# A change to a kernel

A Trainium2 kernel in Tile. Each change is traced through the code before it is run; then its result is given, and at the end why.

## The inputs

From the reference program:

~~~python
D_MODEL = 1024
BATCH = 1
SEQ = 1024
DEPTH = 1
DEC_BATCH = 1
DEC_SEQ = 32
PAST_LEN = 512
CHUNK = 64
Q_BLOCK = 128
PLE_DIM = 256
EPS = 1e-6
A_HEADS = D_MODEL // 128
A_DIM = 64
A_VDIM = 2 * A_DIM
R_HEADS = D_MODEL // 128
R_DK = 64
R_DV = 128
ROPE_BASE = 10000.0
D_FF = -(-8 * D_MODEL // (3 * 256)) * 256
IN_WIDTHS = (
    A_HEADS * 2 * A_DIM,
    A_HEADS * 2 * A_DIM,
    A_HEADS * A_VDIM,
    R_HEADS * R_DK,
    R_HEADS * R_DK,
    R_HEADS * R_DV,
    R_HEADS * R_DV,
    D_MODEL,
    D_MODEL,
)
IN_WIDTH = sum(IN_WIDTHS)
kernel_name = "diffattn_retention_gated_stream_step"
_drawn_inputs = setup_inputs
def setup_inputs(seed: int = 0) -> dict:
    key = jax.random.key(seed)
    ks = jax.random.split(key, 24)
    f32 = jnp.float32
    def nrm(k, shape, s):
        return jax.random.normal(k, shape, f32) * s
    def gain(k, shape):
        return 1.0 + 0.02 * jax.random.normal(k, shape, f32)
    return {
        "x_prompt": nrm(ks[0], (BATCH, SEQ, D_MODEL), 1.0),
        "x_sample": nrm(ks[1], (DEC_BATCH, DEC_SEQ, D_MODEL), 1.0),
        "cache_attn_k": nrm(ks[2], (DEPTH, DEC_BATCH, PAST_LEN, A_HEADS, 2 * A_DIM), 1.0),
        "cache_attn_v": nrm(ks[3], (DEPTH, DEC_BATCH, PAST_LEN, A_HEADS, A_VDIM), 1.0),
        "state_ret": nrm(ks[4], (DEPTH, DEC_BATCH, R_HEADS, R_DK, R_DV), 0.5),
        "p_prompt": nrm(ks[5], (DEPTH, BATCH, SEQ, PLE_DIM), 1.0),
        "p_sample": nrm(ks[6], (DEPTH, DEC_BATCH, DEC_SEQ, PLE_DIM), 1.0),
        "w_in": nrm(ks[7], (DEPTH, D_MODEL, IN_WIDTH), D_MODEL ** -0.5),
        "g_mix_norm": gain(ks[8], (DEPTH, D_MODEL)),
        "g_q_norm": gain(ks[9], (DEPTH, A_DIM)),
        "g_k_norm": gain(ks[10], (DEPTH, A_DIM)),
        "lam_q": nrm(ks[11], (DEPTH, 2, A_DIM), 0.1),
        "lam_k": nrm(ks[12], (DEPTH, 2, A_DIM), 0.1),
        "g_sub_norm": gain(ks[13], (DEPTH, A_VDIM)),
        "g_ret_norm": gain(ks[14], (DEPTH, R_HEADS, R_DV)),
        "w_o": nrm(ks[15], (DEPTH, D_MODEL, D_MODEL), D_MODEL ** -0.5),
        "g_ffn_norm": gain(ks[16], (DEPTH, D_MODEL)),
        "w_ff_gate": nrm(ks[17], (DEPTH, D_MODEL, D_FF), D_MODEL ** -0.5),
        "w_ff_up": nrm(ks[18], (DEPTH, D_MODEL, D_FF), D_MODEL ** -0.5),
        "w_ff_down": nrm(ks[19], (DEPTH, D_FF, D_MODEL), D_FF ** -0.5),
        "g_ple_norm": gain(ks[20], (DEPTH, D_MODEL)),
        "w_ple": nrm(ks[21], (DEPTH, PLE_DIM, D_MODEL), PLE_DIM ** -0.5),
        "w_ple_gate": nrm(ks[22], (DEPTH, D_MODEL, D_MODEL), D_MODEL ** -0.5),
    }
def setup_inputs(seed=0):
    import zlib
    import numpy as np
    out = dict(_drawn_inputs(seed))
    spreads = {}
    factors = {'g_q_norm': 6.523,
     'lam_k': 8.0,
     'g_sub_norm': 6.88,
     'g_ret_norm': 8.0,
     'g_ffn_norm': 4.478,
     'g_ple_norm': 8.0}
    for name, (base, spread) in spreads.items():
        noise = np.random.default_rng([zlib.crc32(name.encode()), seed]).standard_normal(out[name].shape)
        drawn = base * np.exp(spread * noise) if base else spread * noise
        out[name] = __import__('jax').numpy.asarray(drawn.astype(out[name].dtype))
    for name, factor in factors.items():
        out[name] = (out[name] * factor).astype(out[name].dtype)
    return out
~~~

## The kernel

This version passes the check below. Parts that the changes do not touch are left out, as marked.

~~~python
import math
from contextlib import ExitStack
import numpy as np
import concourse.bass as bass
import concourse.bass_isa as bass_isa
import concourse.tile as tile
from concourse import mybir
from concourse._compat import with_exitstack
F32 = mybir.dt.float32
F16 = mybir.dt.float16
BF16 = mybir.dt.bfloat16
I32 = mybir.dt.int32
AF = mybir.ActivationFunctionType
ALU = mybir.AluOpType
AX = mybir.AxisListType
PSUM = bass.MemoryType.PSUM
ABSMAX = bass_isa.ReduceOp.absmax
P = 128
D = 1024
KD = D // P
T = 1056
TP = 1024
TS = 32
NT = 9
H = 8
FF = 2816
NF = FF // P
PAST = 512
CH = 352
NCH = 3
NW = 4
WIDTH = (352, 352, 176, 176)
START = (0, 352, 704, 880)
NS = 13
EPS = 1e-6
LAM_INIT = 0.8 - 0.6 * math.exp(-0.3 * 0)
NEG = -3.0e38
LAG = 4
NQ = 6
FAR = 4
MARGIN = 0.3
def _f(x):
    return float(x)
LAT = 0.13
def V(n, f=1.0, x=0.0):
    return {"V": 0.07 + x + f * n / 960.0}
def S(n, x=0.0):
    return {"S": 0.1 + x + n / 1200.0}
def G(n, x=0.0):
    return {"G": 0.15 + x + 0.0021 * n}
def M(us):
    return {"M": us}
def DM(mb):
    return {"D": mb * 2.9}
def X(us):
    return {"D": us}
def xbar(tiles):
    return 0.5 + 0.027 * tiles
def landed(tiles):
    return ("delay", 2.0 + 0.03 * tiles)
def either(*ds):
    out = {}
    for d in ds:
        out.update(d)
    return out
class Flow:
    def __init__(self, buffers):
        self.free = {e: 0.0 for e in "MVSGD"}
        self.buffers = {k: [0.0] * n for k, n in buffers.items()}
        self.waiting = {k: [] for k in buffers}
        self.events, self.sleepers = {}, {}
        self.ready, self.n, self.now = [], 0, 0.0
    def add(self, gen, prio=0, at=None):
        self.n += 1
        self._step([gen, prio, self.n, self.now if at is None else at, None, False], None)
# ... lines 76 to 142 left out
def iter_later(key, us):
    yield ("delay", us)
    yield ("put", key)
def drain(gen):
    spec = next(gen, None)
    while spec is not None:
        try:
            spec = gen.send(next(iter(spec)) if isinstance(spec, dict) else None)
        except StopIteration:
            return
# ... lines 153 to 179 left out
):
    nc = tc.nc
    DT = tc.tile_pool
# ... lines 183 to 185 left out
    pw_d = dram.tile([KD, P, T], F32, name="pw_d")
    x1_d = dram.tile([KD, P, T], F32, name="x1_d")
    mix_d = dram.tile([H, P, 2, T], F16, name="mix_d")
    a_d = dram.tile([NF - NS, P, 2, T], F16, name="a_d")
    def sm(n, tag, bufs=2, dt=F32):
        return small.tile([P, n], dt, tag=tag, name=tag, bufs=bufs)
    def p2of(out, src, n, tag, norm=False):
        c = sm(n, tag + "c")
        yield V(n)
        nc.vector.tensor_scalar(out=c, in0=src, scalar1=1e-6 if tag == "gn" else 1e-36 if norm else 1e-18,
                                scalar2=1e36 if norm else 1e18, op0=ALU.max, op1=ALU.min)
        yield V(n)
        if norm:
            nc.vector.tensor_scalar(out=out.bitcast(I32), in0=c.bitcast(I32), scalar1=1, scalar2=0x7F800000,
                                    op0=ALU.logical_shift_right, op1=ALU.bitwise_and)
            return
        nc.vector.tensor_scalar(out=out.bitcast(I32), in0=c.bitcast(I32), scalar1=0x7F800000,
                                scalar2=None, op0=ALU.bitwise_and)
    cst_sb = const.tile([P, 3, P], F32, name="cst_sb")
    id32 = cst_sb[:, 0, :]
# ... lines 206 to 208 left out
    neghalf = const.tile([P, 4], F32, name="neghalf")
    nc.vector.memset(neghalf, -0.5)
    gcol_sb = const.tile([P, 3, KD], F32, name="gcol_sb")
    gS = const.tile([P, 3, KD], F32, name="gS")
    gd = const.tile([P, 3], F32, name="gd")
    mixun = const.tile([P, H], F32, name="mixun")
# ... lines 215 to 217 left out
    def stage():
        return stg.tile([P, 2 * T], F32, tag="st", name="st")
    def wtile():
        return wpool.tile([P, 3 * NF * P], F16, tag="w", name="w")
    def spread_max(amax, n, tag, at_bank=None):
# ... lines 223 to 227 left out
        pt = pool.tile([P, 512], F32, tag=key, name="mt")
# ... lines 229 to 241 left out
    def weight_scale(amax, n, gi, tag, pool=True, norm=False, total=False, at_bank=None):
        p2 = sm(n, tag + "p2", 3)
        if total:
# ... lines 245 to 249 left out
            ps = psum.tile([P, 512], F32, tag=key, name="mt")[:, 0:1]
# ... lines 251 to 276 left out
    def weight_scale_now(amax, n, gi, tag):
        g = weight_scale(amax, n, gi, tag)
        try:
            while True:
                next(g)
        except StopIteration as e:
            return e.value
    pending = []
    def step():
        if pending:
            pending.pop(0)()
    def norm_steps(acc, dg, tag, split, late=0, W=CH):
        pending.extend([lambda: None] * late)
        B = W // 4
        box = []
        def first():
            ps = pss.tile([P, 512], F32, tag="ss", name="ss")
# ... lines 294 to 305 left out
        def second():
            ps, d = box
            nc.tensor.matmul(out=ps[:, 0:W], lhsT=ones32[0:B], rhs=d[0:B], start=True, stop=True)
            split(ps[:, 0:W])
        pending.extend((first, second))
    def split_x(g, xhi, xlo, xf, k, rs, gi):
        nc.vector.scalar_tensor_tensor(out=g, in0=xf, scalar=gS[:, gi, k:k + 1], in1=rs, op0=ALU.mult, op1=ALU.mult)
        nc.scalar.copy(xhi, g)
        eng = nc.gpsimd if k % 2 else nc.vector
        eng.tensor_tensor(out=xlo, in0=g, in1=xhi, op=ALU.subtract)
    def square_sum(pool, xf, k0, k1, acc, W=CH):
        for k in range(k0, k1):
            sq = acc if k == 0 else pool.tile([P, W], F32, tag="sq", name="sq")
            nc.scalar.activation(sq, xf(k), AF.Square)
            if k:
                nc.vector.tensor_tensor(out=acc, in0=acc, in1=sq, op=ALU.add)
    ENG = {"V": nc.vector, "S": nc.scalar, "G": nc.gpsimd}
    def copy(e, out, in_):
        (nc.scalar.copy if e == "S" else ENG[e].tensor_copy)(out, in_)
    at = [0]
    def load_block_steps(src, w, b, gi, tag, rowf, out, tail=False, due=None, late=None, hold=None):
        yield ("get", "st")
        st = stage()[:, 0:KD * 256].rearrange("p (k c) -> p k c", k=KD)
# ... lines 329 to 378 left out
    def split_block(w, b, st, s, sk, due=None):
# ... lines 380 to 401 left out
    def mm3(ps, wh, wl, ah, al, first, last):
        nc.tensor.matmul(out=ps, lhsT=wh, rhs=ah, start=first, stop=False)
        nc.tensor.matmul(out=ps, lhsT=wh, rhs=al, start=False, stop=False)
        nc.tensor.matmul(out=ps, lhsT=wl, rhs=ah, start=False, stop=last)
    def pair_tile():
        return wtile()[:, 0:KD * 1024].rearrange("p (k a c) -> p k a c", k=KD, a=2), [None, None]
    def load_pair(srcs, gi, tag, rowf=None):
        w, d = pair_tile()
        for b in range(2):
            drain(load_block_steps(srcs[b], w, b, gi, tag, rowf, d, True))
        return w, d
    with ExitStack() as pa:
        xh = xh_pool.tile([P, KD, 2, T], F16, tag="xh", name="xh")
        ca = pa.enter_context(DT(name="ca", bufs=1))
        xs = ca.tile([P, KD, 2 * TS], F16, name="xs")
        id16 = ca.tile([P, P], F16, name="id16")
        mrow = ca.tile([P, P], BF16, name="mrow")
        nc.vector.memset(mrow, 0.0)
        nc.vector.memset(mrow[0:1, 0:64], 1.0)
        mneg = ca.tile([P, 64], BF16, name="mneg")
        nc.vector.memset(mneg, 0.0)
        nc.vector.memset(mneg[0:1], NEG)
        dec_sb = ca.tile([P, H, 2], F32, name="dec_sb")
        gqk = ca.tile([P, 2, P], F32, name="gqk")
        qkp2 = ca.tile([P, 2], F32, name="qkp2")
        scs = ca.tile([P, 1], F32, name="scs")
        kun = ca.tile([P, 1], F32, name="kun")
        kbound = ca.tile([P, 1], F32, name="kbound")
        lam = ca.tile([P, 1], F32, name="lam")
        nlam = ca.tile([P, 1], F32, name="nlam")
        lsc = ca.tile([P, 1], F32, name="lsc")
        lun = ca.tile([P, 1], F32, name="lun")
        gsub = ca.tile([P, P], F32, name="gsub")
        mb_a = ca.tile([P, 1], F32, name="mb_a")
        hp = pa.enter_context(DT(name="hp", bufs=1))
        wk = pa.enter_context(DT(name="wk", bufs=2))
# ... lines 438 to 440 left out
        ps_o = pa.enter_context(DT(name="ps_o", bufs=3, space=PSUM))
        cs_sb = hp.tile([P, NT, 2, 32], F32, name="cs_sb")
        kT = hp.tile([P, 4, T], F16, name="kT")
        vh = hp.tile([P, NT, 2, P], F16, name="vh")
        oa = hp.tile([P, NQ, P], F32, name="oa")
        qk = hp.tile([P, NQ, P], F32, name="qk")
        qz = [hp.tile([P, P], F32, name="qz%d" % j) for j in range(2)]
        for j in range(2):
            nc.gpsimd.memset(qz[j][64:128], 0.0)
        S2 = hp.tile([P, 2, P], F32, name="S2")
        nc.gpsimd.memset(S2[64:128], 0.0)
        s02 = hp.tile([P, 2, P], F32, name="s02")
        suz = hp.tile([P, 4, P], F32, name="suz")
# ... lines 454 to 458 left out
        gsc = ca.tile([P, 3], F32, name="gsc")
# ... lines 460 to 476 left out
        def const_c():
            yield DM(0.2)
            nc.sync.dma_start(out=cst_sb, in_=cst)
            yield ("delay", 2.0)
            yield ("set", "id")
            yield ("wait", ("x", 0))
            yield V(P)
            nc.vector.tensor_copy(id16, id32)
        def const_g():
# ... lines 486 to 489 left out
            for j in range(2):
# ... lines 491 to 493 left out
                pt = ps_o.tile([P, 512], F32, tag="o", name="t")
# ... lines 495 to 499 left out
        def const_b():
# ... lines 501 to 503 left out
            rows_sb = wk.tile([P, 3, P], F32, tag="th", name="th").rearrange("p a c -> p (a c)")
            lam_sb = wk.tile([P, 2, P], F32, tag="z", name="z", bufs=3)
# ... lines 506 to 571 left out
        def norm_x(i):
            R = P if i < NT - 1 else TS
# ... lines 574 to 589 left out
            sq = pp_.tile([P, 1024], F32, tag="p", name="xsq")
# ... lines 591 to 605 left out
            for b in range(2):
                yield ("get", "o")
                yield M(0.45)
                pt = ps_o.tile([P, 512], F32, tag="o", name="t").rearrange("p (b c) -> p b c", b=4)[:, :, 0:R]
# ... lines 610 to 646 left out
        def fold(i, ps):
# ... lines 648 to 651 left out
            su = wk.tile([P, 4, TS], F32, tag="su", name="su", bufs=1)
# ... lines 653 to 661 left out
        def rms_small(ss, R, n, tag):
            yield G(0, 0.5 + 0.2 * n)
            r = sm(n, tag + "r", 6)
            nc.gpsimd.tensor_scalar(out=ss[0:R], in0=ss[0:R], scalar1=EPS, scalar2=None, op0=ALU.add)
            nc.gpsimd.tensor_tensor(out=r[0:R], in0=ss[0:R], in1=neghalf[0:R, 0:n], op=ALU.pow)
            return r
        def prep_head_a(h, w, e):
# ... lines 669 to 676 left out
            gr = hp.tile([P, P], F32, tag="grn", name="grn", bufs=2)
# ... lines 678 to 685 left out
        def cache_steps(h, dA, e):
# ... lines 687 to 697 left out
            sq = pp_.tile([P, 1024], F32, tag="p", name="csq").bitcast(BF16)
            for m, (n, src) in enumerate(((1024, st[:, 0:1024]), (512, st[:, 1024:1536]))):
                yield ("prio", 2 if due - at[0] > FAR else -2)
                yield S(n, 0.24)
                nc.scalar.activation(sq[:, 0:n], src, AF.Square, accum_out=am[:, m:m + 1])
            yield ("put", "p")
            yield ("get", "o")
            yield M(0.06)
            pt = ps_o.tile([P, 512], F32, tag="o", name="mt")[:, 0:2]
            nc.tensor.matmul(out=pt, lhsT=ones16, rhs=am.bitcast(BF16).rearrange("p (c t) -> p c t", t=2)[:, :, 1], start=True, stop=True)
            ar = sm(2, "car")
            yield V(1, 1.0, 0.3)
            nc.vector.tensor_tensor(out=ar[:, 0:1], in0=pt[:, 0:1], in1=kbound, op=ALU.max)
            dv = sm(1, "cdv")
            nc.vector.tensor_scalar(out=dv, in0=dA[1], scalar1=_f(2.0 ** 35), scalar2=None, op0=ALU.mult)
            nc.vector.scalar_tensor_tensor(out=ar[:, 1:2], in0=dv, scalar=dv, in1=pt[:, 1:2], op0=ALU.mult, op1=ALU.max)
            yield ("put", "o")
            p2 = sm(2, "cp2")
# ... lines 716 to 735 left out
            kcs = hp.tile([P, 4, PAST], F16, tag="kcs", name="kcs")
            vcs = hp.tile([P, 4, 2, P], F16, tag="vcs", name="vcs")
            for m in range(2):
                yield ("prio", 2 if due - at[0] > FAR else -2)
                yield S(512, 0.08)
                nc.scalar.activation(kcs[:, m], kc[:, m], AF.Copy, scale=s[:, 0:1])
                yield V(512, 1.0, 0.06)
                nc.vector.scalar_tensor_tensor(out=kcs[:, 2 + m], in0=kc[:, m], scalar=s[:, 0:1], in1=kcs[:, m],
                                               op0=ALU.mult, op1=ALU.subtract)
            yield S(512, 0.08)
            nc.scalar.activation(vcs[:, :, 0], vc, AF.Copy, scale=s[:, 1:2])
            yield V(512, 1.0, 0.06)
            nc.vector.scalar_tensor_tensor(out=vcs[:, :, 1], in0=vc, scalar=s[:, 1:2], in1=vcs[:, :, 0],
                                           op0=ALU.mult, op1=ALU.subtract)
            e.update(kcs=kcs, vcs=vcs, sc=sc, kre=kre, do_s=do_s, vsc=vsc)
            yield ("put", "st")
            yield ("set", ("cache", h))
        def attend(key, i, R, q4, sblocks, masked, vblocks, NK, sc_ap, do_ap):
            pm, Z = [], sm(2, "Z", 6)
            nm = sm(2, "nm", 6)
            nb = sm(2, "nb", 6)
            for ms in ((0, 1),) if NK <= 512 else ((0,), (1,)):
                yield ("get", "sc")
                yield M(len(ms) * (2 * NK / 2400.0 + 0.03))
                ps = ps_s.tile([P, 1024], F32, tag="sc", name="sc")
                for m in ms:
                    for b0, n, kts in sblocks:
                        o = ps[0:R, 512 * ms.index(m) + b0:512 * ms.index(m) + b0 + n]
                        nc.tensor.matmul(out=o, lhsT=q4[:, m, 0:R], rhs=kts[:, m], start=True, stop=False)
                        if masked and b0 + n == NK:
                            nc.tensor.matmul(out=o[:, n - 64:n], lhsT=mrow[:, 0:R], rhs=mneg, start=False, stop=False)
                        nc.tensor.matmul(out=o, lhsT=q4[:, m, 0:R], rhs=kts[:, 2 + m], start=False, stop=True)
                if m:
                    yield ("put", "q4")
                    yield ("set", ("s",) + key)
                yield V(NK * len(ms))
                mc = slice(ms[0], m + 1)
                pv = ps[0:R, 0:512 * len(ms)].rearrange("p (m c) -> p m c", m=len(ms))[:, :, 0:NK] if NK <= 512 else ps[0:R, 0:NK]
                nc.vector.tensor_reduce(out=nm[0:R, mc], in_=pv, axis=AX.X, op=ALU.max, negate=True)
                g = yield either(V(1, 1.0, 0.06), G(1, 0.2))
                ENG[g].tensor_scalar(out=nb[0:R, mc], in0=nm[0:R, mc], scalar1=sc_ap[0:R], scalar2=None, op0=ALU.mult)
                for m in ms:
                    yield ("get", "p")
                    yield S(NK, 0.14)
                    pt = pp_.tile([P, 1024], F32, tag="p", name="p")
                    if NK % P and not m:
                        nc.gpsimd.memset(pt[:, NK:NK + P - NK % P], 0.0)
                    p0 = 512 * ms.index(m)
                    nc.scalar.activation(pt[0:R, 0:NK], ps[0:R, p0:p0 + NK], AF.Exp, bias=nb[0:R, m:m + 1], scale=sc_ap[0:R],
                                         accum_out=Z[0:R, m:m + 1])
                    pm.append(pt)
                yield ("put", "sc")
            yield V(2)
# ... lines 789 to 792 left out
            nc.vector.scalar_tensor_tensor(out=cz[0:R], in0=rz[0:R, 1:2], scalar=nlam[0:R], in1=Z[0:R, 0:1],
                                           op0=ALU.mult, op1=ALU.mult)
            p0, p1 = pm[0][0:R, 0:NK], pm[1][0:R, 0:NK]
            yield V(NK, 1.0, 0.06)
            nc.vector.scalar_tensor_tensor(out=p0, in0=p1, scalar=cz[0:R], in1=p0, op0=ALU.mult, op1=ALU.add)
            yield ("put", "p")
            yield V(1)
            dz = sm(1, "dz", 6)
            nc.vector.tensor_tensor(out=dz[0:R], in0=rz[0:R, 0:1], in1=do_ap[0:R], op=ALU.mult)
            nb_ = len(vblocks)
            yield ("get", "aT")
            aT = wk.tile([P, 2, 8, P], F16, tag="aT", name="aT")
            for j0 in range(0, nb_, 4):
                js = range(j0, min(j0 + 4, nb_))
                yield ("get", "o")
                yield M(0.107 * len(js))
                pt = ps_o.tile([P, 512], F32, tag="o", name="t").rearrange("p (b c) -> p b c", b=4)
                for j in js:
                    n = vblocks[j][0]
                    nc.tensor.transpose(out=pt[0:n, j - j0, 0:R], in_=pm[0][0:R, j * P:j * P + n], identity=id32[0:R, 0:R])
                if js[-1] == nb_ - 1:
                    yield ("put", "p")
                n, nj = vblocks[js[-1]][0], len(js)
                hi = aT[0:n, 0, j0:j0 + nj, 0:R]
                g = yield either(S(nj * R, 0.05), V(nj * R, 1.0, 0.06))
                if g == "S":
                    nc.scalar.activation(hi, pt[0:n, 0:nj, 0:R], AF.Copy, scale=lsc[0:n])
                else:
                    nc.vector.tensor_scalar(out=hi, in0=pt[0:n, 0:nj, 0:R], scalar1=lsc[0:n], scalar2=None, op0=ALU.mult)
                yield V(nj * R, 1.0, 0.06)
                nc.vector.scalar_tensor_tensor(out=aT[0:n, 1, j0:j0 + nj, 0:R], in0=pt[0:n, 0:nj, 0:R], scalar=lsc[0:n], in1=hi,
                                               op0=ALU.mult, op1=ALU.subtract)
                yield ("put", "o")
            yield ("get", "o")
            yield M(0.165 * nb_)
            po = ps_o.tile([P, 512], F32, tag="o", name="po")[0:R, 0:P]
            for j in range(nb_):
                n, v_hi, v_lo = vblocks[j]
                nc.tensor.matmul(out=po, lhsT=aT[0:n, 0, j, 0:R], rhs=v_hi, start=(j == 0), stop=False)
                nc.tensor.matmul(out=po, lhsT=aT[0:n, 0, j, 0:R], rhs=v_lo, start=False, stop=False)
            for j in range(nb_):
                n, v_hi, v_lo = vblocks[j]
                nc.tensor.matmul(out=po, lhsT=aT[0:n, 1, j, 0:R], rhs=v_hi, start=False, stop=(j == nb_ - 1))
            yield ("put", "aT")
            yield ("set", ("av",) + key)
            u = key[0] * NT + i
# ... lines 839 to 842 left out
            of = wk.tile([P, P], F32, tag="of", name="of")
            nc.scalar.activation(of[0:R], po, AF.Copy, scale=dz[0:R])
            yield ("put", "o")
            yield S(P, 0.0)
            sq = wk.tile([P, P], F32, tag="sqj", name="sqj", bufs=1)
            ss = sm(1, "oss", 6)
            nc.scalar.activation(sq[0:R], of[0:R], AF.Square, scale=_f(P ** -0.5), accum_out=ss[0:R])
            r = yield from rms_small(ss, R, 1, "oa")
            yield V(P, 1.0, 0.06)
# ... lines 852 to 854 left out
        def rotary(h, i, R, zr):
# ... lines 856 to 859 left out
            ta = wk.tile([P, 2, 2, 32], F32, tag="ta", name="ta")
# ... lines 861 to 863 left out
            tb = wk.tile([P, 2, 2, 32], F32, tag="tb", name="tb")
            sinb = cs_sb[0:R, i, 1].unsqueeze(1).unsqueeze(1).broadcast_to([R, 2, 2, 32])
            nc.gpsimd.tensor_tensor(out=tb[0:R], in0=zrv[0:R], in1=sinb, op=ALU.mult)
            yield G(64)
            nc.gpsimd.tensor_tensor(out=qkv[0:R, :, 0], in0=ta[0:R, :, 0], in1=tb[0:R, :, 1], op=ALU.subtract)
            yield G(64)
            nc.gpsimd.tensor_tensor(out=qkv[0:R, :, 1], in0=ta[0:R, :, 1], in1=tb[0:R, :, 0], op=ALU.add)
        def values(h, i, R, ps, kv, zr, dA, e, buf, key):
            yield ("prio", -1)
            t0 = i * P
            yield S(P, 0.05)
            nc.scalar.activation(kv[0:R, 1], ps[0:R, 256:384], AF.Copy, scale=dA[1][0:R])
            if h and i < NT - 1:
                yield ("wait", ("av", h - 1, NT - 2))
            vs_ = _f(2.0 ** -20) if i < NT - 1 else e["vsc"][0:R]
            yield S(P)
            nc.scalar.activation(vh[0:R, i, 0], ps[0:R, 256:384], AF.Copy, scale=vs_)
            for b in range(2):
                yield S(64, 0.05)
                nc.scalar.activation(zr[0:R, 64 - 64 * b:128 - 64 * b], ps[0:R, 384 + 64 * b:448 + 64 * b], AF.Copy,
                                     scale=e["ddec"][0:R, b:b + 1])
            yield V(P)
            nc.vector.scalar_tensor_tensor(out=vh[0:R, i, 1], in0=ps[0:R, 256:384], scalar=vs_, in1=vh[0:R, i, 0],
                                           op0=ALU.mult, op1=ALU.subtract)
            yield ("put", buf)
            yield ("prio", 1)
# ... lines 890 to 893 left out
        def unit_a(h, i, ps, dA, e):
            R, RT = P, P if i < NT - 1 else TS
            t0 = i * P
            yield ("wait", ("pa", h))
            if i == NT - 1:
# ... lines 899 to 903 left out
            z = wk.tile([P, 2, P], F32, tag="z", name="z", bufs=3)
            nc.scalar.activation(z[0:R], ps[0:R, 0:256], AF.Copy, scale=dA[0][0:R])
            yield ("get", "kv")
            kv = wk.tile([P, 2, P], F32, tag="kv", name="kv", bufs=3)
# ... lines 908 to 910 left out
            zr = wk.tile([P, P], F32, tag="zr", name="zr")
# ... lines 912 to 916 left out
            sq = wk.tile([P, 4, 64], F32, tag="sqz", name="sqz")
            nc.scalar.activation(sq[0:R], zg[0:R], AF.Square, scale=0.125)
            yield V(256)
            ss = sm(4, "qss", 6)
            nc.vector.tensor_reduce(out=ss[0:R], in_=sq[0:R], axis=AX.X, op=ALU.add)
            yield ("put", "sqz")
            r = yield from rms_small(ss, R, 4, "qk")
            g = yield either(G(256), V(256))
            ENG[g].tensor_tensor(out=zg[0:R], in0=zg[0:R], in1=r[0:R].unsqueeze(2).broadcast_to([R, 4, 64]), op=ALU.mult)
            g = yield either(G(256), V(256))
            ENG[g].tensor_tensor(out=z[0:R], in0=z[0:R], in1=gqk[0:R], op=ALU.mult)
            yield ("wait", ("v", h, i))
            yield G(128)
            nc.gpsimd.tensor_tensor(out=kv[0:R, 0], in0=z[0:R, 1], in1=kun[0:R].broadcast_to([R, P]), op=ALU.mult)
            nc.sync.dma_start(out=kvo[h, t0:t0 + RT], in_=kv[0:RT])
            yield ("later", ("kv", 3.0))
            if i == NT - 1:
                yield V(P, 0.5)
                nc.vector.tensor_scalar(out=z[0:R, 1], in0=z[0:R, 1], scalar1=e["kre"][0:R], scalar2=None, op0=ALU.mult)
            yield ("get", "qst")
            yield S(384, 0.1)
            st = wk.tile([P, 6, 2, 64], F16, tag="qst", name="qst")
            zqk = z[0:R].rearrange("p a (m c) -> p a m c", m=2)
            sf = st[0:R].rearrange("p g a c -> p (g a) c")
            nc.scalar.copy(sf[:, 0:4:3], zqk[:, 0])
            nc.scalar.copy(st[0:R, 2:4], zqk[:, 1].unsqueeze(2).broadcast_to([R, 2, 2, 64]))
            yield V(384, 1.0, 0.07)
            nc.vector.tensor_tensor(out=sf[:, 1:3], in0=zqk[:, 0], in1=sf[:, 0:4:3], op=ALU.subtract)
            nc.vector.tensor_tensor(out=st[0:R, 4:6], in0=zqk[:, 1].unsqueeze(2).broadcast_to([R, 2, 2, 64]),
                                    in1=st[0:R, 2:4], op=ALU.subtract)
            yield ("put", "z")
            yield ("get", "o")
            yield M(0.336)
            pt = ps_o.tile([P, 1024], F16, tag="o", name="t")
            ptv = pt[:, 0:768].rearrange("p (g c) -> p g c", g=6)
            for g in range(6):
                nc.tensor.transpose(out=ptv[:, g, 0:R], in_=st[0:R, g].rearrange("p a c -> p (a c)"), identity=id16[0:R, 0:R])
            yield ("put", "qst")
            if h and i < NT - 1:
                yield ("wait", ("s", h - 1, NT - 2))
            g = yield either(V(512, 0.5), S(512, -0.09))
            copy(g, kT[:, :, t0:t0 + RT], ptv[:, 2:6, 0:RT])
            yield ("get", "q4")
            g = yield either(V(256, 0.5), S(256, -0.07))
            q4 = wk.tile([P, 2, P], F16, tag="q4", name="q4")
            copy(g, q4[:, :, 0:R], ptv[:, 0:2, 0:R])
            yield ("put", "o")
            if i < NT - 1:
                if i:
                    yield ("wait", ("k", h, i - 1))
                yield ("set", ("k", h, i))
                NK = t0 + P
                sblocks = [(b0, min(512, NK - b0), kT[:, :, b0:min(b0 + 512, NK)]) for b0 in range(0, NK, 512)]
                yield from attend((h, i), i, R, q4, sblocks, True, [(P, vh[:, j, 0], vh[:, j, 1]) for j in range(i + 1)],
                                  NK, scs, e["do_p"])
            else:
                sblocks = [(0, PAST, e["kcs"]), (PAST, TS, kT[:, :, t0:t0 + TS])]
                vblocks = [(P, e["vcs"][:, j, 0], e["vcs"][:, j, 1]) for j in range(4)]
                vblocks.append((P, vh[:, i, 0], vh[:, i, 1]))
                yield from attend((h, i), i, R, q4, sblocks, False, vblocks, PAST + TS, e["sc"], e["do_s"])
            yield ("put", "A")
            yield ("set", ("oa", h, i))
# ... lines 979 to 1012 left out
        def retention(h, i, R, vr, e, box):
# ... lines 1014 to 1016 left out
            pr = ps_o.tile([P, 512], F32, tag="o", name="pr")
            nc.tensor.transpose(out=pr[:, 0:P], in_=qk[:, (h * NT + i) % NQ], identity=id32)
            q0 = qz[(h * NT + i) % 2]
            g = yield either(V(128), S(128, -0.06))
            copy(g, q0[0:64], pr[64:128, 0:P])
            g = yield either(V(128), S(128, -0.06))
            qT = wk.tile([P, P], F32, tag="qT", name="qT")
            copy(g, qT, pr[:, 0:P])
            if h or i:
                yield ("wait", ("S",) + divmod(h * NT + i - 1, NT))
# ... lines 1027 to 1029 left out
            por = ps_o.tile([P, 512], F32, tag="o", name="por")[0:R, 0:P]
# ... lines 1031 to 1035 left out
            inn = wk.tile([P, P], F32, tag="inn", name="inn")
# ... lines 1037 to 1040 left out
            yield ("set", ("ret", h, i))
            gT = _f((1.0 - 2.0 ** (-5 - h)) ** (P if i < NT - 1 else TS))
            yield V(128)
            Sn = S2[:, (h * NT + i) % 2]
# ... lines 1045 to 1056 left out
        def unit_b(h, i, ps, dB, e):
            R, RT = P, P if i < NT - 1 else TS
            t0 = i * P
            yield ("wait", ("pb", h))
            hdB, smx = e["hdB"], e["smx"]
# ... lines 1062 to 1065 left out
            vr = wk.tile([P, P], F32, tag="vr", name="vr")
            nc.scalar.activation(vr[0:R], ps[0:R, 0:128], AF.Copy, scale=dB[0][0:R])
            yield ("get", "th")
            yield S(P, 0.05)
            th = wk.tile([P, 3, P], F32, tag="th", name="th")
            nc.scalar.activation(th[0:R, 0], ps[0:R, 128:256], AF.Tanh, scale=hdB[0:R, 0:1])
            yield S(256, 0.05)
            nc.scalar.activation(th[0:R, 1:3], ps[0:R, 256:512].rearrange("p (a c) -> p a c", a=2), AF.Tanh,
                                 scale=hdB[0:R, 1:2])
            yield V(P)
            gu = wk.tile([P, P], F32, tag="gu", name="gu")
# ... lines 1077 to 1085 left out
            sq = wk.tile([P, P], F32, tag="sqj", name="sqj", bufs=1)
            ss = sm(1, "rss", 6)
            nc.scalar.activation(sq[0:R], por, AF.Square, scale=_f(P ** -0.5), accum_out=ss[0:R])
            r = yield from rms_small(ss, R, 1, "or")
            yield V(P, 1.0, 0.06)
            of = wk.tile([P, P], F32, tag="orf", name="orf", bufs=3)
            nc.vector.scalar_tensor_tensor(out=of[0:R], in0=por, scalar=r[0:R], in1=e["gr"][0:R], op0=ALU.mult, op1=ALU.mult)
            yield ("put", "o")
            g = yield either(G(P), V(P))
            ENG[g].tensor_tensor(out=of[0:R], in0=gu[0:R], in1=of[0:R], op=ALU.mult)
            yield V(P)
# ... lines 1097 to 1099 left out
            mx = wk.tile([P, P], F32, tag="mx", name="mx", bufs=3)
# ... lines 1101 to 1107 left out
            ms = wk.tile([P, 2, P], F16, tag="ms", name="ms")
# ... lines 1109 to 1112 left out
            mt = hp.tile([P, 2, P], F16, tag="mixT", name="mixT", bufs=4)
# ... lines 1114 to 1123 left out
            def steps(b0, b1):
                if b0 == 0:
                    yield ("get", "w")
                    res.extend(pair_tile())
                    yield ("set", ("wt", ab, h))
                yield ("wait", ("wt", ab, h))
                for b in range(b0, b1):
                    yield from load_block_steps(win[h, 2 * ab + b], res[0], b, 0, "wAB"[1 + ab], None, res[1],
                                                due=h * NT + ab * (LAG if h else 9))
                    yield ("set", ("w", ab, h, b))
# ... lines 1134 to 1139 left out
        def load_wo_0():
            yield ("get", "w")
            yield ("wait", "mixun")
            w, d = pair_tile()
            tail["wos"][0] = w, d
            for j in range(2):
                yield from load_block_steps(wo[j], w, j, None, "o", mixun, d)
            yield ("set", "wo0")
# ... lines 1148 to 1150 left out
            def late():
                if j == 0:
                    yield ("get", "w")
                    tail["wos"][1] = pair_tile()
                    yield ("set", "wo1")
                yield ("wait", "wo1")
                tail["wos"][1][1][j] = d[j]
                return tail["wos"][1][0]
# ... lines 1159 to 1196 left out
        def ple(part):
            yield ("wait", "ple")
            pp16, wp16, pd = tail["ple"]
            for m in (2 * part,):
                for pair in (((m, 0), (m, 1)), ((m + 1, 0), (m + 1, 1)), ((m, 2), (m + 1, 2))):
                    for n, (j, c) in enumerate(pair):
                        yield ("get", "pj")
                        yield M(0.89)
                        pp = ps_j.tile([P, 512], F32, tag="pj", name="pj")[:, 0:CH]
# ... lines 1206 to 1211 left out
                        if n == 0:
                            pws = pp_.tile([P, 1024], F32, tag="p", name="pws")[:, 0:2 * CH].rearrange("p (a t) -> p a t", a=2)
# ... lines 1214 to 1224 left out
        def last_mix():
            for i in range(NT):
                yield ("wait", ("b", H - 1, i))
            nc.sync.dma_start(out=tail["mixs"][:, H - 1], in_=mix_d[H - 1])
        def stream():
# ... lines 1230 to 1238 left out
            for s in range(NT * H + LAG):
                at[0] = s
                h, i = divmod(s, NT)
                if h < H:
# ... lines 1243 to 1270 left out
                    ps = ps_j.tile([P, 512], F32, tag="pj", name="pj")
# ... lines 1272 to 1276 left out
                if s >= LAG:
# ... lines 1278 to 1283 left out
                    ps = ps_j.tile([P, 512], F32, tag="pj", name="pj")
                    yield from project(wBs[h][0], ps, i, s)
                    if (h, i) == (H - 1, NT - 1):
                        tail["mixs"] = xh_pool.tile([P, KD, 2, T], F16, tag="xh", name="mixs")
# ... lines 1288 to 1304 left out
    def bank():
        return psb.tile([P, 512], F32, tag="ps", name="ps")[:, 0:CH]
    rf = const.tile([P, NF], F32, name="rf")
    HK = KD // 2
    A1, A2, A4, S1, S2, S3, S4 = range(7)
    T2, T3, T4 = range(3)
    with ExitStack() as pc:
        ap = pc.enter_context(DT(name="ap0", bufs=1))
        rows_a = [ap.tile([P, 2, T], F16, name="a%d" % j) for j in range(2)]
        def a_row(j):
            return rows_a[j if j < NS else j - NS]
        back, halves = [], {}
        def down_mm(ps, wt, js, c, first=True, last=True):
            cs = slice(c * CH, (c + 1) * CH)
            for j in js:
                a = back[j] if j < NF - NS else a_row(j)
                nc.tensor.matmul(out=ps, lhsT=wt[:, 0, j], rhs=a[:, 0, cs], start=(first and j == js[0]), stop=False)
                nc.tensor.matmul(out=ps, lhsT=wt[:, 1, j], rhs=a[:, 0, cs], start=False, stop=False)
                nc.tensor.matmul(out=ps, lhsT=wt[:, 2, j], rhs=a[:, 1, cs], start=False, stop=(last and j == js[-1]))
                if j == 5:
                    step()
        with ExitStack() as pw:
            tp = pw.enter_context(DT(name="tp", bufs=1, side="right"))
            tT = [tp.tile([P, 3, HK, 2, WIDTH[2 * p]], F16, name="tT%d" % p) for p in range(2)]
# ... lines 1329 to 1334 left out
            def span(c):
                return slice(START[c], START[c] + WIDTH[c])
            def bank_w(c):
                return psb.tile([P, 512], F32, tag="ps", name="ps")[:, 0:WIDTH[c]]
            def either_tt(n, out, in0, in1, op):
                g = yield either(V(n), G(n))
                ENG[g].tensor_tensor(out=out, in0=in0, in1=in1, op=op)
            ROWS = (1, 2)
            def parts16(key, out, src):
                p, name, k = key
                n, CW = ROWS[p], WIDTH[2 * p]
                yield S(n * CW, 0.05)
                nc.scalar.copy(out[0], src)
                yield from either_tt(n * CW, out[1], src, out[0], ALU.subtract)
                for j in range(n):
                    yield ("set", ("o", p, name, k + j))
            def sums(c, k):
                p, CW = c // 2, WIDTH[c]
                n = ROWS[p]
                W = n * CW
# ... lines 1355 to 1358 left out
                def row(ks):
                    return xh1[:, ks, 0, cs], xh1[:, ks, 1, cs]
                def tr(i):
                    return t[:, i, lo, 0], t[:, i, lo, 1]
# ... lines 1363 to 1384 left out
            def residual(c):
                p, odd = divmod(c, 2)
                CW = WIDTH[c]
                cs = span(c)
                xf = xc.tile([P, KD, CW], F32, tag="xf%d" % p, name="xf", bufs=2)
# ... lines 1390 to 1393 left out
                acc = wkb.tile([P, CH], F32, tag="acc", name="acc")[:, 0:n * CW]
                for m in range(KD):
# ... lines 1396 to 1406 left out
                    sq = wkb.tile([P, CH], F32, tag="sq", name="sq")[:, 0:n * CW] if m >= n else acc
# ... lines 1408 to 1415 left out
                B = CW // 4
                ps = pss.tile([P, 512], F32, tag="ss", name="ss")
# ... lines 1418 to 1428 left out
                dg = wkb.tile([P, CH], F32, tag="dg", name="dg")[:, 0:CW]
# ... lines 1430 to 1448 left out
                yield ("put", "ss")
            def split(j, w, s, i, src):
                yield S(HK * P, 0.18)
                nc.scalar.activation(w[:, i, 0], src, AF.Copy, scale=s)
                yield ("delay", 0.4)
                yield V(HK * P, 1.0, 0.06)
                nc.vector.scalar_tensor_tensor(out=w[:, i, 1], in0=src, scalar=s, in1=w[:, i, 0], op0=ALU.mult, op1=ALU.subtract)
                yield ("set", ("gw", j, i))
            def comb_w(out, in0, in1, op):
                yield G(HK * P, 0.1)
                nc.gpsimd.tensor_tensor(out=out, in0=in0, in1=in1, op=op)
                yield ("delay", 0.6)
# ... lines 1461 to 1542 left out
            def gu_out(key, j, cs, pg, pu):
# ... lines 1544 to 1546 left out
                th = tp.tile([P, CH], F32, tag="th", name="th", bufs=2)[:, 0:CW]
# ... lines 1548 to 1560 left out
            def gu_sums(j, p):
                ca, cb = span(2 * p), span(2 * p + 1)
                CW = WIDTH[2 * p]
                def sn(tag):
                    return tp.tile([P, CH], F32, tag=tag, name=tag, bufs=2)[:, 0:CW]
                def product(n):
                    yield ("wait", ("pp", j, p, n))
                    yield ("delay", 0.25)
                    return banks[j, p, n]
                def comb(out, in0, ps, op=ALU.add):
                    yield V(CW, 1.0, 0.06)
                    nc.vector.tensor_tensor(out=out, in0=in0, in1=ps, op=op)
# ... lines 1573 to 1629 left out
            def stream_bc():
# ... lines 1631 to 1654 left out
                for j, p in [(0, 0), (1, 0), (0, 1), (1, 1)] + [(j, p) for j in range(2, NF) for p in range(2)]:
# ... lines 1656 to 1660 left out
                    if (j, p) == (2, 0):
                        pb.close()
                        ap = pc.enter_context(DT(name="ap1", bufs=1))
                        rows_a.extend(ap.tile([P, 2, T], F16, name="a%d" % n) for n in range(2, NS))
# ... lines 1665 to 1687 left out
        wk = pc.enter_context(DT(name="wkC", bufs=2))
        back.extend(ap.tile([P, 2, T], F16, name="b%d" % j) for j in range(NF - NS))
        x2 = xh_pool.tile([P, KD, T], F32, tag="xh", name="x2")
# ... lines 1691 to 1694 left out
        def down_out(ps, d, m, c):
            cs = slice(c * CH, (c + 1) * CH)
            nc.vector.scalar_tensor_tensor(out=x2[:, m, cs], in0=ps, scalar=d, in1=x2[:, m, cs], op0=ALU.mult, op1=ALU.add)
# ... lines 1698 to 1717 left out
        def norm2_sum(pool, c):
            acc = pool.tile([P, CH], F32, tag="acc", name="acc", bufs=1)
            square_sum(pool, lambda k: x2[:, k, c * CH:(c + 1) * CH], 0, KD, acc)
            return acc
        def norm2(pool, acc, xt, c):
            def split(rs):
                for k in range(KD):
                    split_x(pool.tile([P, CH], F32, tag="sq", name="sx"), xt[k // 4][:, k % 4, 0], xt[k // 4][:, k % 4, 1],
                            x2[:, k, c * CH:(c + 1) * CH], k, rs, 2)
            norm_steps(acc, lambda: pool.tile([P, CH], F32, tag="sq", name="dg"), "ne", split)
        def parts(t):
            return t.rearrange("p (k a c) -> p k a c", k=4, a=2)
# ... lines 1730 to 1754 left out
    with ExitStack() as pe:
        wb = pe.enter_context(DT(name="wbE", bufs=1))
        wk = pe.enter_context(DT(name="wkE", bufs=2))
        xts = [xt0] + [[parts(wb.tile([P, 8 * CH], F16, name="xh2_%d%d" % (c, j))) for j in range(2)] for c in (1, 2)]
        for c in range(NCH):
            cs = slice(c * CH, (c + 1) * CH)
            pws = wk.tile([P, KD, CH], F32, tag="pws", name="pws")
# ... lines 1762 to 1764 left out
            for m in range(KD):
# ... lines 1766 to 1770 left out
                for j in range(n):
# ... lines 1772 to 1778 left out
                    th = wk.tile([P, CH], F32, tag="th", name="th")[:, js]
                    nc.scalar.activation(th, ps, AF.Tanh, scale=hdp[:, m // 2:m // 2 + 1])
                    nc.vector.scalar_tensor_tensor(out=th, in0=th, scalar=1.0, in1=pws[:, m, js], op0=ALU.add, op1=ALU.mult)
                    yo = wk.tile([P, CH], F32, tag="yo", name="yo", bufs=3)[:, js]
# ... lines 1783 to 1814 left out
    def col(b, h, n):
        return w[:, :, b + n * h:b + n * h + n]
# ... lines 1817 to 1822 left out
    def cols(m, n):
        k = m.shape[0] // P
        return m.reshape(k, P, m.shape[1] // n, n).transpose(2, 1, 0, 3)
# ... lines 1826 to 1845 left out
_OUTS = [("yT", (KD, P, T)), ("kvo", (H, T, 2, P)), ("ro", (2, H, 64, P))]
def _assemble(yT, kvo, ro):
    y = yT.reshape(D, T).T
    kv = kvo.transpose(2, 1, 0, 3)
    c = np.ascontiguousarray
    return (c(y[:TP])[None], c(y[TP:])[None],
            c(kv[0, :TP])[None, None], c(kv[1, :TP])[None, None], c(ro[0])[None, None],
            c(kv[0, TP:])[None, None], c(kv[1, TP:])[None, None], c(ro[1])[None, None])
def kernel(**inputs):
# ... lines 1855 to 1860 left out
    for name, a in _layout(inputs).items():
        arrays[f"in_{name}_dram"] = a
        args.append(nc.dram_tensor(f"in_{name}_dram", a.shape, _mybir.dt.from_np(a.dtype), kind="ExternalInput").ap())
    for i, (_, shape) in enumerate(_OUTS):
        args.append(nc.dram_tensor(f"out_{i}_dram", shape, _mybir.dt.float32, kind="ExternalOutput").ap())
# ... lines 1866 to 1870 left out
~~~

## The check

Each version is built for the chip and then run in the instruction-level simulator with its race detector on. The run must end, and the outputs must be finite and agree with the reference within bounds. A version can fail by a data race, a semaphore race, a deadlock, NaN or inf, wrong values, a read of memory that it has not written, or a refusal by the build. The simulator fills memory that was never written with NaN and refuses most reads of bytes that still belong to an earlier tile. Tile gives a tile its slot at its first write; tiles of one tag take their slots in the order in which the code first writes them, while other ready work may be reordered; a deadlock over slots is found when the kernel is built. The race detector takes semaphore waits and drains, with what follows from them, as order. Queue order serves between TensorE's matmuls and transposes, except in the row-tile case below; on another engine it does not order a compute instruction's write after an earlier compute instruction's read, whatever the distance. It also counts as data races, when nothing orders them, two engines on one PSUM bank and 32-partition quadrant, reads included; two matmuls from different row tiles of one tiling mode into one bank and quadrant; and two Pool instructions in which different Q7 cores both read or both write the same 16 partitions, the cores being counted from each operand's start partition. A wait on an engine's compute instruction covers its earlier compute instructions. Most reads of SBUF or PSUM bytes last written under another tensor's name are refused, padding included.

## Change 1, to the kernel above

~~~diff
--- before.py
+++ after.py
@@ -795,34 +795,28 @@
             p0, p1 = pm[0][0:R, 0:NK], pm[1][0:R, 0:NK]
             yield V(NK, 1.0, 0.06)
             nc.vector.scalar_tensor_tensor(out=p0, in0=p1, scalar=cz[0:R], in1=p0, op0=ALU.mult, op1=ALU.add)
-            yield ("put", "p")
             yield V(1)
             dz = sm(1, "dz", 6)
             nc.vector.tensor_tensor(out=dz[0:R], in0=rz[0:R, 0:1], in1=do_ap[0:R], op=ALU.mult)
             nb_ = len(vblocks)
+            NB = nb_ * P
+            pf = pm[1].bitcast(F16)
+            hi, lo, src = pf[0:R, 0:NB], pf[0:R, NB:2 * NB], pm[0][0:R, 0:NB]
+            g = yield either(S(NB, 0.05), V(NB, 1.0, 0.06))
+            if g == "S":
+                nc.scalar.activation(hi, src, AF.Copy, scale=lsc[0:R])
+            else:
+                nc.vector.tensor_scalar(out=hi, in0=src, scalar1=lsc[0:R], scalar2=None, op0=ALU.mult)
+            yield V(NB, 1.0, 0.06)
+            nc.vector.scalar_tensor_tensor(out=lo, in0=src, scalar=lsc[0:R], in1=hi, op0=ALU.mult, op1=ALU.subtract)
+            yield ("put", "p")
             yield ("get", "aT")
-            aT = wk.tile([P, 2, 8, P], F16, tag="aT", name="aT")
-            for j0 in range(0, nb_, 4):
-                js = range(j0, min(j0 + 4, nb_))
-                yield ("get", "o")
-                yield M(0.107 * len(js))
-                pt = ps_o.tile([P, 512], F32, tag="o", name="t").rearrange("p (b c) -> p b c", b=4)
-                for j in js:
-                    n = vblocks[j][0]
-                    nc.tensor.transpose(out=pt[0:n, j - j0, 0:R], in_=pm[0][0:R, j * P:j * P + n], identity=id32[0:R, 0:R])
-                if js[-1] == nb_ - 1:
-                    yield ("put", "p")
-                n, nj = vblocks[js[-1]][0], len(js)
-                hi = aT[0:n, 0, j0:j0 + nj, 0:R]
-                g = yield either(S(nj * R, 0.05), V(nj * R, 1.0, 0.06))
-                if g == "S":
-                    nc.scalar.activation(hi, pt[0:n, 0:nj, 0:R], AF.Copy, scale=lsc[0:n])
-                else:
-                    nc.vector.tensor_scalar(out=hi, in0=pt[0:n, 0:nj, 0:R], scalar1=lsc[0:n], scalar2=None, op0=ALU.mult)
-                yield V(nj * R, 1.0, 0.06)
-                nc.vector.scalar_tensor_tensor(out=aT[0:n, 1, j0:j0 + nj, 0:R], in0=pt[0:n, 0:nj, 0:R], scalar=lsc[0:n], in1=hi,
-                                               op0=ALU.mult, op1=ALU.subtract)
-                yield ("put", "o")
+            RT = P if i < NT - 1 else TS
+            aT = wk.tile([P, 2 * 8 * P], F16, tag="aT", name="aT")[:, 0:2 * NB].rearrange("p (a j c) -> p a j c", a=2, c=P)
+            yield X(xbar(2 * nb_ * RT // 16))
+            nc.sync.dma_start_transpose(out=aT.rearrange("p a j c -> p (a j) c")[:, :, 0:RT], in_=pf[0:RT, 0:2 * NB])
+            yield landed(2 * nb_ * RT // 16)
+            yield ("put", "p")
             yield ("get", "o")
             yield M(0.165 * nb_)
             po = ps_o.tile([P, 512], F32, tag="o", name="po")[0:R, 0:P]
@@ -945,22 +939,16 @@
             nc.vector.tensor_tensor(out=st[0:R, 4:6], in0=zqk[:, 1].unsqueeze(2).broadcast_to([R, 2, 2, 64]),
                                     in1=st[0:R, 2:4], op=ALU.subtract)
             yield ("put", "z")
-            yield ("get", "o")
-            yield M(0.336)
-            pt = ps_o.tile([P, 1024], F16, tag="o", name="t")
-            ptv = pt[:, 0:768].rearrange("p (g c) -> p g c", g=6)
-            for g in range(6):
-                nc.tensor.transpose(out=ptv[:, g, 0:R], in_=st[0:R, g].rearrange("p a c -> p (a c)"), identity=id16[0:R, 0:R])
-            yield ("put", "qst")
             if h and i < NT - 1:
                 yield ("wait", ("s", h - 1, NT - 2))
-            g = yield either(V(512, 0.5), S(512, -0.09))
-            copy(g, kT[:, :, t0:t0 + RT], ptv[:, 2:6, 0:RT])
             yield ("get", "q4")
-            g = yield either(V(256, 0.5), S(256, -0.07))
+            rows = st[0:RT].rearrange("p g a c -> p (g a c)")
             q4 = wk.tile([P, 2, P], F16, tag="q4", name="q4")
-            copy(g, q4[:, :, 0:R], ptv[:, 0:2, 0:R])
-            yield ("put", "o")
+            yield X(xbar(6 * RT // 16))
+            nc.sync.dma_start_transpose(out=q4[:, :, 0:RT], in_=rows[:, 0:256])
+            nc.sync.dma_start_transpose(out=kT[:, :, t0:t0 + RT], in_=rows[:, 256:768])
+            yield landed(6 * RT // 16)
+            yield ("put", "qst")
             if i < NT - 1:
                 if i:
                     yield ("wait", ("k", h, i - 1))
~~~

### Trace

1. The diff, hunk by hunk.
- Hunk 1a, `attend`: the first `("put", "p")` moves down; `pf = pm[1].bitcast(F16)` receives `hi` and `lo`, made from `src = pm[0][0:R, 0:NB]` on R = 128 partitions.
- Hunk 1b: the TensorE transposes through tag "o" and the PSUM-side split go; `aT` becomes a flat [P, 2048] F16 tile filled by one `dma_start_transpose` from `pf[0:RT, 0:2 * NB]` into columns 0:RT.
- Hunk 2, `unit_a`: six TensorE transposes and two copies go; `q4[:, :, 0:RT]` and `kT[:, :, t0:t0 + RT]` are filled by two transposing DMAs from `st[0:RT]`; the "o" get and put go; `("put", "qst")` moves last.

2. Sizes in `pf`. `pm[1]` is [128, 1024] F32, so `pf` has 2048 F16 columns.
- i = 0: NK = 128, nb_ = 1, NB = 128; hi 0:128, lo 128:256.
- i = 4: NB = 640; lo ends at 1280.
- i = 7: NB = 1024; lo ends at 2048, an exact fit.
- i = 8: NK = 544, five vblocks, NB = 640.
`aT` needs 2·NB ≤ 2048 elements, 4096 bytes as before, so SBUF use is unchanged.

3. Is `src` fully written? At i = 8 it spans columns 0:640 of `pm[0]`. Exp writes 0:544, and `nc.gpsimd.memset(pt[:, NK:NK + P - NK % P], 0.0)` writes 544:640 for m = 0, since 544 % 128 = 32 and 544 + 96 = 640. For prompt tiles NB = NK. That memset covers the tail.

4. Is `pm[1]` overwritten while still needed? Its last read is the VectorE `scalar_tensor_tensor(out=p0, in0=p1, ...)`. `hi` reads `pm[0]`, which that instruction writes, so `hi` waits on it as a data dependency, on ScalarE or on VectorE. `lo` waits on `hi`. The DMA reads F16 columns 0:2·NB, all written by `hi` and `lo` under the same tile.

5. Layout of `aT`. Block (a j) of the output takes source columns 128·(a·nb_ + j) onward. Block j < nb_ is `hi`, block nb_ + j is `lo`, which matches `aT[0:n, 0, j]` and `aT[0:n, 1, j]`. The scale `lsc` was indexed by key partitions and is now indexed by query partitions; the lines writing `lsc` are left out.

6. Legality of the transposing DMAs. The Trainium skill, DMA: Bandwidth & Descriptors, asks for an SP or ACT issuer, an SBUF destination, a 2-byte dtype, a partition count that is a multiple of 16, and 32-byte alignment.
- Issuer `nc.sync`, dtype F16, destinations `aT`, `q4`, `kT` in SBUF.
- Partitions RT = 128 or 32.
- `kT` offset t0·2 = 256·i bytes; block step T·2 = 2112 = 66·32 bytes.
- `rows[:, 256:768]` starts at byte 512; `aT` and `q4` block steps are 256 bytes.
The same page warns of two transposing streams in flight; all three DMAs issue from SP, one stream. Each printed condition is met. The kernel already defines `xbar` and `landed`, but their other uses are left out.

7. How much of `q4` is written, and how much is read? `unit_a` sets `R, RT = P, P if i < NT - 1 else TS`, so R = 128 always and RT = 32 at i = 8. The removed line was `copy(g, q4[:, :, 0:R], ptv[:, 0:2, 0:R])`, all 128 columns. The new line writes `q4[:, :, 0:RT]`.
- i = 0 to 7: RT = 128, whole tile written.
- i = 8: columns 0:32 only.
The call is `attend((h, i), i, R, q4, sblocks, False, vblocks, PAST + TS, ...)` with R = 128, and the score matmul reads `lhsT=q4[:, m, 0:R]`. At (h, i) = (0, 8) it therefore reads columns 32:128 of both m blocks, 192 bytes per block per partition, that no instruction wrote in this tile. `q4` is a fresh tile from `wk` (`bufs=2`) at each unit. It is the ninth of its tag, so its slot last held the `q4` of an earlier i, fully written. Those bytes still belong to the earlier tile, and the simulator refuses such a read. No printed line between the DMA and the matmul fills them; the start of `attend` down to that matmul is printed whole. This holds on every schedule.

8. `aT` at i = 8 has the same gap. `attend` recomputes `RT = P if i < NT - 1 else TS` and the DMA writes `[:, :, 0:RT]`, columns 0:32 of each of ten blocks. The unchanged matmuls read `lhsT=aT[0:n, 0, j, 0:R]` with R = 128. Columns 32:128 hold an earlier `aT` tile's bytes. This read depends on the scores of step 7, so it comes second.

9. `kT` at i = 8: written at 1024:1056, read as `kT[:, :, t0:t0 + TS]`, the same 32 columns, and the removed copy also stopped at RT. For prompt tiles `("wait", ("k", h, i - 1))` keeps all earlier blocks written before `sblocks` reads 0:NK. The overwrite by the next head still follows `("wait", ("s", h - 1, NT - 2))` in trace order, and Tile makes the DMA wait on those matmul reads.

10. Token counts. "p": two gets, two puts, as before. Previously the first put freed `pm[1]` and the second `pm[0]`; now `pm[0]` is finished after `lo` and `pm[1]` after the DMA. So the first put stands for the younger tile while the older role is reversed: m = 0 is allocated first, freed first. Tile waits for a free slot at a first write, and neither release needs another "p" tile: the DMA needs only an `aT` slot, obtained by `("get", "aT")`. "o": get and put pairs are removed together in both hunks. "qst" is now held across the wait on ("s", h − 1, 7) and the "q4" get. The holder of "q4" puts it after its score matmuls, which need "sc" but no "qst". The unit (h − 1, 7) took its "qst" earlier in the stream order as far as printed; the buffer counts and `_step` are left out, so a stall is not shown.

11. Neighbours on the SP queue. The new DMAs sit among `kvo` stores and weight loads, and a waiting DMA holds later ones. A transposing DMA waits on ScalarE and VectorE writes of `st` or `pf` and on TensorE reads of old slots, all traced before it. A cycle would need one of those to depend on a later SP entry; none is printed.

12. Removed waits. The PSUM transposes carried the order from `st` and `pm[0]` to their consumers; the DMA reads and writes now carry it through Tile's tracked dependencies. PSUM traffic only shrinks.

13. Weighing. Certain on every schedule: the matmul at (0, 8) reading `q4[:, m, 0:128]` after `dma_start_transpose(out=q4[:, :, 0:RT])` wrote 32 columns, then the same fault in `aT`. Possible but not shown: a build refusal of the SBUF-source transpose shapes, or a token stall, either of which would come earlier. Tiles i = 0 to 7 of head 0 trace clean. The forecast is a refused read of an earlier tile's bytes in `q4` at the first sample tile.

Verdict before the run: it reads memory that it has not written, or goes out of bounds (chance of passing: 4 in 100).

### Result

The version read memory that it had not written, or went out of bounds.

~~~text
RuntimeError: Attempt to read data for sbuf tensor q4_1901 (id: 398) accessed memory that's potentially conflicting with
  - q4_1466 (line 946, id: 313)
~~~

## Trying a fix

Step 7 found this: `q4_1901` (id 398) is the sample tile's `q4`, and columns 32:128 still belong to `q4_1466` (id 313, line 946). Step 8's `aT` gap is the same slip. Both DMAs must transpose R query rows; only `kT` keeps RT.

~~~diff
--- before.py
+++ after.py
@@ -815,5 +815,5 @@
             aT = wk.tile([P, 2 * 8 * P], F16, tag="aT", name="aT")[:, 0:2 * NB].rearrange("p (a j c) -> p a j c", a=2, c=P)
             yield X(xbar(2 * nb_ * RT // 16))
-            nc.sync.dma_start_transpose(out=aT.rearrange("p a j c -> p (a j) c")[:, :, 0:RT], in_=pf[0:RT, 0:2 * NB])
+            nc.sync.dma_start_transpose(out=aT.rearrange("p a j c -> p (a j) c")[:, :, 0:R], in_=pf[0:R, 0:2 * NB])
             yield landed(2 * nb_ * RT // 16)
             yield ("put", "p")
@@ -943,9 +943,9 @@
                 yield ("wait", ("s", h - 1, NT - 2))
             yield ("get", "q4")
-            rows = st[0:RT].rearrange("p g a c -> p (g a c)")
+            rows = st[0:R].rearrange("p g a c -> p (g a c)")
             q4 = wk.tile([P, 2, P], F16, tag="q4", name="q4")
             yield X(xbar(6 * RT // 16))
-            nc.sync.dma_start_transpose(out=q4[:, :, 0:RT], in_=rows[:, 0:256])
-            nc.sync.dma_start_transpose(out=kT[:, :, t0:t0 + RT], in_=rows[:, 256:768])
+            nc.sync.dma_start_transpose(out=q4[:, :, 0:R], in_=rows[:, 0:256])
+            nc.sync.dma_start_transpose(out=kT[:, :, t0:t0 + RT], in_=rows[0:RT, 256:768])
             yield landed(6 * RT // 16)
             yield ("put", "qst")
~~~

With R = 128, `q4` and `aT` are written in every column the matmuls read. Their sources are ready: `st[0:R]` and `pf[0:R, 0:2 * NB]` are written on all 128 rows, as the removed TensorE transposes needed. Yields and tile order stay, so token order and space do not move. The remaining risk is a fault that the refusal hid, such as the 32-row `kT` transpose or a race over a later head's slots. A pass is likelier. Chance of passing: 80 in 100.

The patched version passed the check.

The pass confirms the fault and its repair: `q4` and `aT` receive values in the columns read, so the patch cures it; it was not run on a chip. The `aT` hunk was not tested alone. The cause's "must transpose R query rows" is too strong: clearing columns 32:128 would also do. The forecast's "as the removed TensorE transposes needed" fits `st`; for `pf` it is false, since they read `pm[0]`. The `xbar` estimates still count RT.

## Why change 1 failed

The check's rule decides: most reads of bytes that still belong to an earlier tile are refused, the score matmul's read of `q4` here included. Before the change `copy(g, q4[:, :, 0:R], ptv[:, 0:2, 0:R])` protected the score matmul, and the `hi` and `lo` writes up to `0:R` protected `aT`.

Columns of `lhsT` become output partitions, so the stale bytes feed only query rows 32:128. Whether those reach an output rests on left-out lines; harm on a chip is unsettled.

The trace in hindsight. Step 7 decided it, and step 8's gap in `aT` is closed in the patched version too.

Step 10 is false in "the first put stands for the younger tile", though its "m = 0 is allocated first, freed first" is true: after the change the first put follows the last read of `pm[0]`, the older tile; the younger was freed first in the original.

The build accepted the transposes and found no deadlock, which settles the doubts of steps 10, 11 and 13 for the checker. Step 5 rested on the left-out `lsc` lines and step 10 on left-out buffer counts; the patched version keeps `lsc[0:R]` and its values agree with the reference.

To carry over. When the write that fills a freshly allocated tile is narrowed, as here by a DMA over the valid rows (RT in place of R), compare the written slice with every later read of that tile on each trip where it is narrower, including unchanged matmul operands in a callee.
